# A change to a kernel

A Trainium2 kernel in Tile. Each change is traced through the code before it is run; then its result is given, and at the end why.

## The inputs

From the reference program:

~~~python
D_MODEL = 1024
BATCH = 1
SEQ = 256
DEPTH = 2
HEAD_DIM = 64
ROPE_DIM = HEAD_DIM // 4
ROPE_THETA = 500000.0
NORM_EPS = 1e-6
Q_BLOCK = 128
SCALE = HEAD_DIM ** -0.5
NEG = -1e30
FORCE = 1e9
NSA_HEADS = 5
CMP_BLOCK = 32
CMP_STRIDE = 16
CMP_HIDDEN = 128
SLC_BLOCK = 64
SLC_TOPN = 16
WIN = 512
DSA_HEADS = 5
IDX_HEADS = 8
IDX_DIM = 32
IDX_ROPE_DIM = IDX_DIM // 4
DSA_TOPK_MAX = 256
DIL_PAIRS = ((128, 1), (512, 4), (2048, 16))
DIL_HEADS_PER_GROUP = 2
DIL_HEADS = len(DIL_PAIRS) * DIL_HEADS_PER_GROUP
DIL_KEYS = DIL_PAIRS[0][0] // DIL_PAIRS[0][1] + 1
D_MIX = (NSA_HEADS + DSA_HEADS + DIL_HEADS) * HEAD_DIM
D_FF = 2816
CONV_WIDTH = 3
IN_SPLITS = (
    NSA_HEADS * HEAD_DIM,
    HEAD_DIM, HEAD_DIM,
    HEAD_DIM, HEAD_DIM,
    HEAD_DIM, HEAD_DIM,
    3 * NSA_HEADS,
    DSA_HEADS * HEAD_DIM, HEAD_DIM, HEAD_DIM,
    IDX_HEADS * IDX_DIM, IDX_DIM, IDX_HEADS,
    DIL_HEADS * HEAD_DIM, DIL_HEADS * HEAD_DIM, DIL_HEADS * HEAD_DIM,
)
def setup_inputs(seed: int = 0) -> dict:
    key = jax.random.key(seed)
    ks = jax.random.split(key, 13)
    nrm = lambda k, shape, scale: jax.random.normal(k, shape, jnp.float32) * scale
    return {
        'x': nrm(ks[0], (BATCH, SEQ, D_MODEL), 1.0),
        'norm1_g': 1.0 + nrm(ks[1], (DEPTH, D_MODEL), 0.01),
        'w_in': nrm(ks[2], (DEPTH, D_MODEL, D_IN), D_MODEL ** -0.5),
        'cmp_pos': nrm(ks[3], (DEPTH, 2, CMP_BLOCK, HEAD_DIM), 0.02),
        'cmp_w1': nrm(ks[4], (DEPTH, 2, CMP_BLOCK * HEAD_DIM, CMP_HIDDEN), (CMP_BLOCK * HEAD_DIM) ** -0.5),
        'cmp_w2': nrm(ks[5], (DEPTH, 2, CMP_HIDDEN, HEAD_DIM), CMP_HIDDEN ** -0.5),
        'w_out': nrm(ks[6], (DEPTH, D_MIX, D_MODEL), D_MIX ** -0.5),
        'norm2_g': 1.0 + nrm(ks[7], (DEPTH, D_MODEL), 0.01),
        'w_up': nrm(ks[8], (DEPTH, D_MODEL, 2 * D_FF), D_MODEL ** -0.5),
        'conv_w': nrm(ks[9], (DEPTH, CONV_WIDTH, D_FF), CONV_WIDTH ** -0.5),
        'conv_b': nrm(ks[10], (DEPTH, D_FF), 0.01),
        'w_down': nrm(ks[11], (DEPTH, D_FF, D_MODEL), D_FF ** -0.5),
        'final_g': 1.0 + nrm(ks[12], (D_MODEL,), 0.01),
    }
def setup_inputs(seed=0):
    import zlib
    import numpy as np
    out = dict(_drawn_inputs(seed))
    spreads = {}
    factors = {'norm1_g': 2.968, 'cmp_pos': 7.3, 'norm2_g': 3.979, 'conv_b': 5.569, 'final_g': 5.769}
    for name, (base, spread) in spreads.items():
        noise = np.random.default_rng([zlib.crc32(name.encode()), seed]).standard_normal(out[name].shape)
        drawn = base * np.exp(spread * noise) if base else spread * noise
        out[name] = __import__('jax').numpy.asarray(drawn.astype(out[name].dtype))
    for name, factor in factors.items():
        out[name] = (out[name] * factor).astype(out[name].dtype)
    return out
~~~

## The kernel

This version passes the check below. Parts that the changes do not touch are left out, as marked.

~~~python
import math
from contextlib import ExitStack, nullcontext
from functools import partial
from itertools import chain, zip_longest
import numpy as np
import concourse.bass as bass
import concourse.tile as tile
from concourse import mybir
from concourse._compat import with_exitstack
F32 = mybir.dt.float32
FR = mybir.dt.float32r
BF = mybir.dt.bfloat16
AF = mybir.ActivationFunctionType
OP = mybir.AluOpType
AX = mybir.AxisListType
L = 256
D = 1024
DEPTH = 2
DFF = 2816
NEG = -1e30
GONE = -3e38
LAG = 3
AHEAD = 5
NST, NHL = 5, 8
EPS = 1e-6
C_TAB, C_CB, C_M01, C_BLK, C_SEL, C_CAUS = 0, 96, 128, 160, 168, 184
CONSTS_W = C_CAUS + 128
B_CAUS, B_DIL = 0, 256
P_N2, P_CB, P_POS, P_CW = 0, 16, 60, 124
PARAMS_W = P_CW + 132
PIECES = ((0, 384), (384, 336), (1103, 360), (719, 384), (1463, 384), (1847, 384), (2231, 384))
W_IN = {c: sum(n for _, n in PIECES[:j]) for j, (c, n) in enumerate(PIECES)}
GROUPS = ((0, 1), (2, 3), (4,), (5, 6), (7,))
CONSTB_W = B_DIL + 6 * 128
def shape_constants():
    def rope(rot):
        inv = 1.0 / (500000.0 ** (np.arange(0, rot, 2, dtype=np.float32) / np.float32(rot)))
        ang = np.arange(L, dtype=np.float32)[:, None] * inv[None, :].astype(np.float32)
        c, s = np.cos(ang).astype(np.float32), np.sin(ang).astype(np.float32)
        return np.concatenate([c, c], 1), np.concatenate([s, -s], 1)
    ch, sh = rope(16)
    ci, si = rope(8)
    tab = np.concatenate([ch, sh, ci, si], 1).reshape(2, 128, 48).transpose(1, 0, 2)
    f = np.zeros((128, CONSTS_W), np.float32)
# ... lines 45 to 64 left out
def trunk(ctx, tc, x, xt, w_in, cmp_w1, cmp_w2, w_out, w_up, w_down, final_g, gains, params, eye, consts_f, consts_b, out):
    nc = tc.nc
    V, S, G, PE = nc.vector, nc.scalar, nc.gpsimd, nc.tensor
    keep = ctx.enter_context(tc.tile_pool(name="keep", bufs=1))
    wst = ctx.enter_context(tc.tile_pool(name="wst", bufs=1))
    act = ctx.enter_context(tc.tile_pool(name="act", bufs=1))
    def banks(es, *layout):
        pools = {r: es.enter_context(tc.tile_pool(name="ps_" + r, bufs=n, space=bass.MemoryType.PSUM,
                                                  reuse_waits="tile")) for r, n in layout}
        return lambda r: pools[r].tile([128, 512], F32, name="b" + r, tag=r)
    turn = [0]
    def evac(o, i):
        turn[0] += 1
        if turn[0] % 2:
            S.copy(o, i)
        else:
            V.tensor_copy(o, i)
    xr = keep.tile([128, 2, D], F32, name="xr")
    ident = keep.tile([128, 128], F32, name="ident")
    cola = keep.tile([128, 16], F32, name="cola")
    nc.scalar.dma_start(cola, gains)
    zero = keep.tile([128, 256], BF, name="zero")
    V.memset(zero, 0.0)
    warm = keep.tile([128, 2], F32, name="warm")
    V.memset(warm, 0.0)
    S.activation(warm, warm, AF.Exp)
    cf = keep.tile([128, CONSTS_W], F32, name="cf")
    cb = keep.tile([128, CONSTB_W], BF, name="cb")
    tab = cf[:, C_TAB:C_TAB + 96].rearrange("p (t c) -> p t c", t=2)
    cbias = cf[:, C_CB:C_CB + 32].rearrange("p (t n) -> p t n", t=2)
    cm01 = cf[:, C_M01:C_M01 + 32].rearrange("p (t n) -> p t n", t=2)
    blk = cf[:80, C_BLK:C_BLK + 5]
    sel = cf[:, C_SEL:C_SEL + 16]
    causf = cf[:, C_CAUS:C_CAUS + 128]
    causw = cb[:, B_CAUS:B_CAUS + 256]
    dilw = [cb[:, B_DIL + g * 256:B_DIL + (g + 1) * 256] for g in range(3)]
    neghalf = keep.tile([128, 2], F32, name="neghalf")
    V.memset(neghalf, -0.5)
    cols = keep.tile([128, PARAMS_W], F32, name="cols")
    gain1 = [cola[:, 8 * i:8 * i + 8] for i in range(DEPTH)]
    gain2 = [cols[:, P_N2 + 8 * i:P_N2 + 8 * i + 8] for i in range(DEPTH)]
    colp = cols[:, P_POS:P_POS + 64].rearrange("p (l c j) -> p l c j", l=DEPTH, c=2)
    def after(ins):
        return tc.issue_after(ins) if ins else nullcontext()
    def weight(src, a, n, then=None, behind=(None, None)):
        st = wst.tile([128, 1024], F32, name="st", tag="st", bufs=NST)
        hl = wst.tile([128, 2048], FR, name="hl", tag="hl", bufs=NHL)
        sv = st[:, :a * n].rearrange("p (a n) -> p a n", a=a)
        hv, lv = (hl[:, z:z + a * n].rearrange("p (a n) -> p a n", a=a) for z in (0, 1024))
        nc.sync.dma_start(st[:, :a * n], src)
        if then:
            then()
        with after(behind[0]):
            S.copy(hv, sv)
        with after(behind[1]):
            V.tensor_sub(lv, sv, hv.bitcast(F32))
        return hv, lv
    def piece(w, o, p, n):
        return w[o:o + p * n].rearrange("(p n) -> p n", n=n)
    def w_in_chunk(i, c0, n, then=(None,) * 4, behind=(None, None)):
        w = piece(w_in[i], W_IN[c0] * D, 4 * 128, 2 * n)
        return [weight(w[h * 128:(h + 1) * 128], 2, n, then[h], behind) for h in range(4)]
    def rms(ss, name):
        ms = keep.tile([128, 2], F32, name=name + "m", tag="ms", bufs=2)
        r = keep.tile([128, 2], F32, name=name, tag="rstd", bufs=2)
        G.tensor_add(ms, ss[:, :, 0], ss[:, :, 1])
        G.tensor_scalar(ms, ms, 1.0 / D, EPS, op0=OP.mult, op1=OP.add)
        G.tensor_tensor(r, ms, neghalf, op=OP.pow)
        return r
    def sumsq(ss, t, n):
        junk = keep.tile([128, 512], BF, name="junk", tag="junk", bufs=1)
        return S.activation(junk, xr[:, t, n * 512:(n + 1) * 512], AF.Square, accum_out=ss[:, t, n:n + 1])
    def new_ssq():
        return keep.tile([128, 2, 2], F32, name="ssq", tag="ssq", bufs=2)
    def transposed(bank, src, gain, hi, lo, k0, nk, role="t"):
        b = bank(role)
        for j in range(nk):
            for t in range(2):
                PE.transpose(b[:, j * 256 + t * 128:j * 256 + (t + 1) * 128],
                             src[:, t, (k0 + j) * 128:(k0 + j + 1) * 128], ident)
        h, l = (z[k0 // 4][:, k0 % 4:k0 % 4 + nk, :] for z in (hi, lo))
        for j in range(nk):
            g = gain[:, k0 + j:k0 + j + 1]
            bj = b[:, j * 256:(j + 1) * 256]
            l0 = S.activation(h[:, j, :], bj, AF.Copy, scale=g)
            l1 = V.scalar_tensor_tensor(l[:, j, :], bj, g, h[:, j, :].bitcast(F32), op0=OP.mult, op1=OP.subtract)
        return l0, l1
    def act_half():
        z = act.tile([128, 4, 2, L], FR, name="ahl", tag="ahl", bufs=3)
        return z[:, :, 0, :], z[:, :, 1, :], z
    def act_pair():
        return tuple(zip(act_half(), act_half()))
    def mm3(b, ahi, alo, whi, wlo, first, last):
        PE.matmul(b, ahi, whi, start=first, stop=False)
        PE.matmul(b, ahi, wlo, start=False, stop=False)
        return PE.matmul(b, alo, whi, start=False, stop=last)
    for i in range(DEPTH):
        with ExitStack() as es:
            if i == 0:
                bank = banks(es, ("t", 2), ("d", 2), ("s", 2), ("o", 2))
            else:
                bank = banks(es, ("d", 2), ("s", 2), ("t", 2), ("o", 2))
            pj = es.enter_context(tc.tile_pool(name="pj", bufs=1, reuse_waits="tile"))
            tmp = es.enter_context(tc.tile_pool(name="tmp", bufs=2, reuse_waits="tile"))
            w2 = pj.tile([128, 2, 64], F32, name="w2")
            first = second = None
            if i == 0:
                def idle(n):
                    b = bank("d")
                    for j in range(n):
                        PE.matmul(b[:, :256], zero[:, 0:128], zero, start=j == 0, stop=j == n - 1)
                idle(20)
                xq = [tmp.tile([128, 2, L], F32, name="xq", tag="P", bufs=5) for _ in range(4)]
                nc.sync.dma_start(xq[0].rearrange("p k t -> p (k t)"), xt[0])
                ssq = new_ssq()
                hhi, hlo, hhl = act_pair()
                first, second = [], []
                def later_loads(j):
                    if j < 3:
                        nc.sync.dma_start(xq[j + 1].rearrange("p k t -> p (k t)"), xt[j + 1])
                    elif j == 3:
                        nc.sync.dma_start(ident, eye)
                    elif j == 5:
                        for t in range(2):
                            nc.sync.dma_start(xr[:, t, :], x[0, t * 128:(t + 1) * 128, :])
                    elif j == 7:
                        nc.sync.dma_start(cf, consts_f)
                for j in range(8):
                    if j < 4:
                        for b in range(2):
                            k = 2 * j + b
                            g, h = gain1[0][:, k:k + 1], hhi[k // 4][:, k % 4, :]
                            S.activation(h, xq[j][:, b], AF.Copy, scale=g)
                            V.scalar_tensor_tensor(hlo[k // 4][:, k % 4, :], xq[j][:, b], g, h.bitcast(F32),
                                                   op0=OP.mult, op1=OP.subtract)
                    c, n = PIECES[j // 4]
                    w = piece(w_in[0], W_IN[c] * D, 4 * 128, 2 * n)[j % 4 * 128:(j % 4 + 1) * 128]
                    (first, second)[j // 4].append(weight(w, 2, n, partial(later_loads, j)))
            rstd = None
            rs8, rs16, rsh = (pj.tile([128, 2], F32, name=f"rs{j}") for j in range(3))
            def squares():
                for t in range(2):
                    sumsq(ssq, t, 0)
                    junk = pj.tile([128, 512], BF, name="junkv", tag="selb")
                    xs = xr[:, t, 512:D]
                    V.scalar_tensor_tensor(junk, xs, 1.0, xs, op0=OP.mult, op1=OP.mult, accum_out=ssq[:, t, 1:2])
            def scales():
                nonlocal rstd
                rstd = rms(ssq, "rstd")
                for r, f in ((rs8, -0.125), (rs16, 0.0625), (rsh, 0.5)):
                    last = G.tensor_scalar(r, rstd, f, None, op0=OP.mult)
                with after(last.ins):
                    if i == 0:
                        nc.gpsimd.dma_start(cols, params)
                    nc.gpsimd.dma_start(w2, cmp_w2[i].rearrange("h (c d) -> h c d", c=2))
                    if i == 0:
                        nc.gpsimd.dma_start(cb, consts_b)
            def project(c0, n, done, wh=None, role="d", lag=LAG):
                wh = wh or w_in_chunk(i, c0, n)
                bs = [bank(role), bank(role)]
                for half in range(4):
                    for t in range(2):
                        for k in range(2):
                            kk = half * 2 + k
                            q = slice(t * 128, (t + 1) * 128)
                            newest[0] = mm3(bs[t][:, :n], hhi[kk // 4][:, kk % 4, q], hlo[kk // 4][:, kk % 4, q],
                                wh[half][0][:, k, :], wh[half][1][:, k, :], kk == 0, kk == 7)
                        yield
                for t in range(2):
                    f = done(t, bs[t])
                    if f:
                        later.append([lag + t, f])
                yield
            dense, later, newest = [], [], [None]
            def fill(n=1000):
                while n and (dense or later):
                    n -= 1
                    for e in later:
                        e[0] -= 1
                    while later and later[0][0] <= 0:
                        later.pop(0)[1]()
                    while dense:
                        try:
                            next(dense[0])
                            break
                        except StopIteration:
                            dense.pop(0)
            def a_put(o, b, r, t):
                S.activation(o, b, AF.Copy, scale=r[:, t:t + 1])
            def v_put(o, b, r, t):
                V.tensor_scalar(o, b, r[:, t:t + 1], None, op0=OP.mult)
            def rope(src, dst, hw, t, e=None, twice=False):
                e = e or G
                o = 0 if hw == 8 else 32
                n = list(src.shape[:-1]) + [2 * hw]
                x1 = [slice(None)] * (len(n) - 1)
                cs, sn = tab[:, t, o:o + 2 * hw], tab[:, t, o + 2 * hw:o + 4 * hw]
                for _ in range(len(n) - 2):
                    cs, sn = cs[:, None], sn[:, None]
                p = tmp.tile(n, F32, name="rp", tag="rp")
                q = tmp.tile(n, F32, name="rq", tag="rq")
                at = lambda z, a, b: z[tuple(x1 + [slice(a, b)])]
                e.tensor_mul(p, at(src, 0, 2 * hw), cs.to_broadcast(n))
                e.tensor_mul(q, at(src, 0, 2 * hw), sn.to_broadcast(n))
                for a, b in ((0, hw), (hw, 0)):
                    u, v = at(p, a, a + hw), at(q, b, b + hw)
                    d = dst[..., a:a + hw]
                    if twice:
                        u, v = (z[:, :, None, :].to_broadcast(list(d.shape)) for z in (u, v))
                    e.tensor_add(d, u, v)
            def heads(ap, nh, d=64):
                return ap.rearrange("p (h d) -> p h d", h=nh, d=d)
            def turned(ins):
                b = bank("t")
                for j, src in enumerate(ins):
                    PE.transpose(b[:, j * 128:(j + 1) * 128], src, ident)
                return heads(b, 4, 128)[:, :len(ins), :]
            def scores(groups, qk):
                bs = [bank("s") for _ in groups]
                for j in range(max(map(len, groups))):
                    for b, segs in zip(bs, groups):
                        for t, h, o, nk in segs[j:j + 1]:
                            qa, ka = qk(t, h, nk)
                            PE.matmul(b[:, o:o + nk], qa, ka, start=True, stop=True)
                return bs
            def softmax_group(b, P, segs, mask, nm, den, col):
                for t, h, o, nk in segs:
                    c = slice(col(t, h), col(t, h) + 1)
                    V.tensor_tensor_reduce(P[:, o:o + nk], b[:, o:o + nk], mask(t, h), 1.0, 3e38, op0=OP.add,
                                           op1=OP.min, accum_out=nm[:, c])
                    S.activation(P[:, o:o + nk], P[:, o:o + nk], AF.Exp, bias=nm[:, c], scale=-1.0,
                                 accum_out=den[:, c])
            def split(o, src):
                S.copy(o[0], src)
                V.tensor_sub(o[1], src, o[0].bitcast(F32))
            def turn_P(P, n, tag="T"):
                b = bank("t")
                for j in range(n):
                    PE.transpose(b[:, j * 128:(j + 1) * 128], P[:, j * 128:(j + 1) * 128], ident)
                T = tmp.tile([128, 4, 128], F32, name="T", tag=tag, bufs={"T": 4, "P": 5}[tag])
                evac(T[:, :n, :], heads(b, 4, 128)[:, :n, :])
                return T
            def in_a_row(todo):
                last = None
                for product in chain(*zip_longest(*todo)):
                    if product:
                        with after(last):
                            last = product().ins
# ... lines 313 to 318 left out
                def product(t, hs, mv, j, nb):
                    c, p = hs[0] // 2, 64 - 64 * (hs[0] % 2)
                    return PE.matmul(acc[c // 2][p:p + 64, c % 2:c % 2 + len(hs), t, :], vv[:, 2, j, :], mv,
                                     start=t == 1 and j == 0, stop=t == 0)
# ... lines 323 to 328 left out
            def slot(t, h):
                return (h // 2, h % 2) if h < 4 or t else (2, 1)
            def pairs(src, t):
                o = 256 if t else 192
                return [src[:, 0:128], src[:, 128:256], src[:, o:o + 128]]
            def runs_of(segs):
                r = []
                for t, h, o, nk in segs:
                    if r and r[-1][0] == t and r[-1][1][0] // 4 == h // 4:
                        r[-1][1].append(h)
                    else:
                        r.append((t, [h], o, nk // 128))
                return r
            m0 = act_half()[:2]
            vv = pj.tile([128, 3, 2, 64], F32, name="vv")
            PI = pj.tile([128, 2, 360], F32, name="PI")
            def put_i(t, b):
                a_put(PI[:, t, 64:352], b[:, 64:352], rstd, t)
                a_put(vv[:, 2, t, :], b[:, 0:64], rstd, t)
                v_put(PI[:, t, 352:360], b[:, 352:360], rs16, t)
                rope(heads(PI[:, t, 64:352], 9, 32), heads(PI[:, t, 64:352], 9, 32), 4, t)
            ik = pj.tile([128, L], FR, name="ik")
            selb = pj.tile([128, 2, 256], BF, name="selb", tag="selb")
            def indexer_keys():
                kd = tmp.tile([128, 2, 4, 32], F32, name="kd", tag="Q", bufs=3)
                S.copy(kd, PI[:, :, None, 320:352].to_broadcast([128, 2, 4, 32]))
                b = bank("t")
                for t in range(2):
                    PE.transpose(b[:, t * 128:(t + 1) * 128], kd[:, t].rearrange("p a d -> p (a d)"), ident)
                S.copy(ik, b[:, :256])
                for p in (32, 96):
                    V.tensor_sub(ik[p:p + 32, :], b[p:p + 32, :256], ik[p:p + 32, :].bitcast(F32))
                yield
            def indexer(t):
                nk = 128 * (t + 1)
                per = 512 // nk
                acc = pj.tile([128, nk], F32, name=f"acc{t}")
# ... lines 366 to 368 left out
                for g in range(2):
                    qd = tmp.tile([128, 4, 4, 32], F32, name="qd", tag="Q", bufs=3)
# ... lines 371 to 375 left out
                    iq = tmp.tile([128, 512], FR, name="iq", tag="iq", bufs=1)
                    S.copy(iq, b)
                    V.tensor_sub(iq[64:128, :], b[64:128, :], iq[64:128, :].bitcast(F32))
                    for h0 in range(0, 4, per):
                        b = bank("s")
                        for j in range(per):
                            PE.matmul(b[:, j * nk:(j + 1) * nk], iq[:, (h0 + j) * 128:(h0 + j + 1) * 128], ik[:, :nk],
                                      start=True, stop=True)
                        r = tmp.tile([128, 512], F32, name="rel", tag="Q", bufs=3)
                        S.activation(r, b, AF.Relu)
                        for j in range(per):
                            h = 352 + 4 * g + h0 + j
                            V.scalar_tensor_tensor(acc, r[:, j * nk:(j + 1) * nk], PI[:, t, h:h + 1], acc,
                                                   op0=OP.mult, op1=OP.add)
                        yield
                for k in range(8):
                    m8 = tmp.tile([128, 8], F32, name="m8", tag="m8")
                    V.max(m8, acc)
                    V.match_replace(acc, m8, acc, GONE)
                    if k % 2:
                        yield
                V.tensor_scalar(selb[:, t, :nk], acc, GONE, -NEG, op0=OP.not_equal, op1=OP.mult)
                V.tensor_tensor(selb[:, t, nk - 128:nk], selb[:, t, nk - 128:nk], causw[:, 128:256], op=OP.max)
            qbT = pj.tile([128, 2, 4, 128], F32, name="qbT")
            kbT = qbT[:, :, 3, :]
            def put_b(t, b):
                PB = tmp.tile([128, 448], F32, name="PB", tag="PX")
                a_put(PB[:, 0:320], b[:, 0:320], rs8, t)
                v_put(heads(PB[:, 320:448], 2), b[:, None, 320:384].to_broadcast([128, 2, 64]), rstd, t)
                rope(heads(PB, 7), heads(PB, 7), 8, t)
                return lambda: evac(qbT[:, t], turned(pairs(PB, t) + [PB[:, 320:448]]))
            PA = pj.tile([128, 2, 512], F32, name="PA", tag="PA")
            qcT = pj.tile([128, 2, 3, 128], F32, name="qcT", tag="qcT")
            qrT = pj.tile([128, 2, 5, 128], FR, name="qrT", tag="qrT")
            def put_a0(t, b):
                QR = tmp.tile([128, 5, 2, 64], F32, name="QR", tag="PX")
                a_put(QR, heads(b[:, 0:320], 5)[:, :, None, :].to_broadcast([128, 5, 2, 64]), rs8, t)
                v_put(PA[:, t, 0:320], b[:, 0:320], rs8, t)
                v_put(PA[:, t, 320:512].rearrange("p (a d) -> p a d", d=64)[:, 0:3:2, :],
                      b[:, None, 320:384].to_broadcast([128, 2, 64]), rstd, t)
                rope(QR[:, :, 0], QR, 8, t, V, twice=True)
                def rest():
                    evac(qcT[:, t], turned(pairs(PA[:, t], t)))
                    for h, n in ((0, 3), (3, 2)):
                        b = turned([QR[:, h + j].rearrange("p a d -> p (a d)") for j in range(n)])
                        d = qrT[:, t, h:h + n, :]
                        S.copy(d, b)
                        V.tensor_sub(d[64:128], b[64:128], d[64:128].bitcast(F32))
                return rest
            PV = pj.tile([128, 2, 256], F32, name="PV")
            ksw = pj.tile([128, 2, 2, 2, 128], FR, name="ksw")
            gate = pj.tile([128, 2, 15], F32, name="gate")
            u2 = [pj.tile([128, 128], F32, name=f"u2{c}") for c in range(2)]
            def put_a1(t, b):
                v_put(PA[:, t, 384:448], b[:, 0:64], rstd, t)
                ab = b[:, 64:320].rearrange("p (a c d) -> p a c d", a=2, c=2)
                pv = PV[:, t].rearrange("p (a c d) -> p a c d", a=2, c=2)
                a_put(pv, ab[:, :, 0:1, :].to_broadcast([128, 2, 2, 64]), rstd, t)
                rope(pv, pv, 8, t, V)
                a_put(vv[:, 0:2, t, :], ab[:, :, 1, :], rstd, t)
                S.activation(gate[:, t], b[:, 320:335], AF.Tanh, scale=rsh[:, t:t + 1])
                def rest():
                    b = turned([PA[:, t, 320:448], PA[:, t, 384:512], PV[:, t, 0:128], PV[:, t, 128:256]])
                    for c in range(2):
                        for p in range(2):
                            q = slice(64 * p, 64 * p + 64)
                            V.tensor_copy(u2[c][q, t * 64:(t + 1) * 64], b[q, (c + p) % 2, p::2])
                    split([ksw[:, z, :, t, :] for z in range(2)], b[:, 2:4, :])
                return rest
            qT = pj.tile([128, 2, 3, 128], F32, name="qdT")
            kT = pj.tile([128, 3, 2, 128], F32, name="kdT")
            vd = pj.tile([128, 2, 384], F32, name="vd")
            def put_qk(r, dst):
                def put(t, b):
                    P_ = tmp.tile([128, 384], F32, name="PC", tag="PX")
                    a_put(P_, b[:, :384], r(), t)
                    rope(heads(P_, 6), heads(P_, 6), 8, t)
                    return lambda: evac(dst(t), turned([P_[:, a * 128:(a + 1) * 128] for a in range(3)]))
                return put
            dense += [project(0, 384, put_a0, first, lag=LAG + 3 * (i == 0)),
                      project(384, 336, put_a1, second, role="s", lag=LAG + 2 * (i == 0)),
                      project(1103, 360, put_i),
                      project(719, 384, put_b),
                      project(1463, 384, put_qk(lambda: rs8, lambda t: qT[:, t])),
                      project(1847, 384, put_qk(lambda: rstd, lambda t: kT[:, :, t, :])),
                      project(2231, 384, lambda t, b: a_put(vd[:, t, :], b[:, :384], rstd, t))]
            if i == 0:
                squares()
            scales()
            fill(18 + AHEAD + 2 * (i == 0))
            V.tensor_scalar(gate, gate, 0.5, 0.5, op0=OP.mult, op1=OP.add)
            gt = gate.rearrange("p t (h c) -> p t h c", c=3)
            oa = []
            def accumulator():
                return [bank("o").rearrange("p (c t q) -> p c t q", c=2, t=2) for _ in range(2)]
            def compressed():
                raw2 = []
                for c in range(2):
                    r = pj.tile([128, 17, 16], F32, name=f"raw{c}", tag=f"raw{c}")
                    G.memset(r[:, 0:16, 15], 0.0)
                    G.memset(r[:, 16], 0.0)
                    V.tensor_tensor(r[:, 0:16, 0:15],
                                    bass.AP(tensor=u2[c].tensor, offset=u2[c].offset,
                                            ap=[u2[c].ap[0], [1, 16], [8, 15]]),
                                    colp[:, i, c, :, None].to_broadcast([128, 16, 15]), op=OP.add)
                    raw2.append(r.rearrange("p j n -> p (j n)"))
                hs_ = []
                for c in range(2):
                    w1 = wst.tile([128, 16, 128], F32, name="w1", tag="hl", bufs=NHL)
                    nc.sync.dma_start(w1.rearrange("p j h -> p (j h)"), cmp_w1[i, c])
                    hb = bank("o")
# ... lines 487 to 490 left out
                    o = tmp.tile([128, 128], F32, name="hsum", tag="hsum")
# ... lines 492 to 494 left out
                for c in range(2):
                    PE.matmul(hb[:, c * 16:(c + 1) * 16], hs_[c], sel, start=True, stop=True)
                yield
                hx = pj.tile([128, 32], F32, name="hx")
                V.tensor_copy(hx, hb[:, :32])
                h3 = pj.tile([128, 32], F32, name="h3")
                V.tensor_mul(h3, hx, hx)
                V.tensor_scalar(h3, h3, 0.044715, 1.0, op0=OP.mult, op1=OP.add)
                V.tensor_mul(h3, h3, hx)
                S.activation(h3, h3, AF.Tanh, scale=math.sqrt(2.0 / math.pi))
                V.tensor_scalar(hx, hx, 0.5, None, op0=OP.mult)
                hid = pj.tile([128, 2, 16], F32, name="hid")
                V.scalar_tensor_tensor(hid.rearrange("p c n -> p (c n)"), h3, 1.0, hx, op0=OP.add, op1=OP.mult)
                vb = bank("o")
                w2k = pj.tile([128, 2, 64], F32, name="w2k")
                G.tensor_copy(w2k, w2[:, 0, None, :].to_broadcast([128, 2, 64]))
                PE.matmul(vb[:, 0:16], w2k.rearrange("p a d -> p (a d)"), hid[:, 0, :], start=True, stop=True)
                hr = pj.tile([128, 5, 16], F32, name="hr")
                V.tensor_copy(hr, hid[:, 1, None, :].to_broadcast([128, 5, 16]))
                PE.matmul(vb[:80, 64:128], hr.rearrange("p h n -> p (h n)"), w2[:, 1, :], start=True, stop=True)
                kbd = pj.tile([128, 2, 16], F32, name="kbd")
                V.memset(kbd, 0.0)
                V.tensor_copy(kbd[0:64, 0, :], vb[0:64, 0:16])
                V.tensor_copy(kbd[64:128, 1, :], vb[64:128, 0:16])
                vbd = pj.tile([80, 5, 64], F32, name="vbd")
                V.tensor_tensor(vbd, vb[:80, None, 64:128].to_broadcast([80, 5, 64]),
                                blk[:, :, None].to_broadcast([80, 5, 64]), op=OP.mult)
                yield
                sb = bank("s")
                for t in range(2):
                    for h2 in range(3):
                        o = t * 80 + h2 * 32
                        k2 = kbd.rearrange("p a n -> p (a n)") if h2 < 2 else kbd[:, slot(t, 4)[1], :]
                        PE.matmul(sb[:, o:o + k2.shape[1]], qcT[:, t, h2, :], k2, start=True, stop=True)
                sc = pj.tile([128, 2, 5, 16], F32, name="sc")
                V.tensor_tensor(sc, sb[:, :160].rearrange("p (t h n) -> p t h n", t=2, h=5),
                                cbias[:, :, None, :].to_broadcast([128, 2, 5, 16]), op=OP.add)
                cm = pj.tile([128, 2, 5], F32, name="cm")
                V.tensor_reduce(cm, sc, axis=AX.X, op=OP.min)
                V.tensor_tensor(sc, sc, cm[:, :, :, None].to_broadcast([128, 2, 5, 16]), op=OP.subtract)
                S.activation(sc, sc, AF.Exp, scale=-1.0)
                V.tensor_tensor(sc, sc, cm01[:, :, None, :].to_broadcast([128, 2, 5, 16]), op=OP.mult)
                cden = pj.tile([128, 2, 5], F32, name="cden")
                V.tensor_reduce(cden, sc, axis=AX.X, op=OP.add)
                V.tensor_scalar(cden, cden, 1e-30, None, op0=OP.max)
                cfac = pj.tile([128, 2, 5], F32, name="cfac")
                V.reciprocal(cfac, cden)
                V.tensor_mul(cfac, cfac, gt[:, :, :, 0])
                V.tensor_tensor(sc, sc, cfac[:, :, :, None].to_broadcast([128, 2, 5, 16]), op=OP.mult)
                yield
                pcT = pj.tile([80, 2, 128], F32, name="pcT")
# ... lines 546 to 550 left out
                for c in range(3):
                    w = vbd.rearrange("p h d -> p (h d)")[:, c * 128:min(c * 128 + 128, 320)]
                    PE.matmul(oa[0][c // 2][:w.shape[1], c % 2].rearrange("p t c -> p (t c)"), w,
                              pcT.rearrange("p t c -> p (t c)"), start=c != 1, stop=False)
                yield
            def caus_bias(t, h):
                return causw[:, 0 if t else 128:256]
            def indexed(acc):
                nm = pj.tile([128, 12], F32, name="nm")
                den, rec = (pj.tile([128, 4, 3], F32, name=z) for z in ("den", "rec"))
                def qk(t, h, nk):
                    j, p = slot(t, h)
                    return qbT[64 * p:64 * p + 64, t, j, :], kbT[64 * p:64 * p + 64, :nk // 128, :]
                def part(ps):
                    values_t([(segs, turn_P(P, sum(z[3] for z in segs) // 128)) for segs, P in ps], acc)
                ready = []
                for g, segs in enumerate(G5):
# ... lines 568 to 570 left out
                    P = tmp.tile([128, 512], F32, name="P", tag="P", bufs=5)
                    softmax_group(bs[g % 2], P, segs, lambda t, h: selb[:, t, :128 * (t + 1)], nm,
                                  den.rearrange("p g j -> p (g j)"), lambda t, h: at[t, h])
                    n = len(segs)
                    V.reciprocal(rec[:, g, :n], den[:, g, :n])
                    for j, (t, h, o, nk) in enumerate(segs):
                        V.tensor_scalar(P[:, o:o + nk], P[:, o:o + nk], rec[:, g, j:j + 1], None, op0=OP.mult)
                    yield
                    ready.append((segs, P))
# ... lines 580 to 584 left out
            def both():
                nm, den, rec = (pj.tile([128, 8, 4], F32, name=z) for z in ("nms", "dens", "recs"))
                GN = [[(1, 0)], [(1, 1)], [(1, 2)], [(1, 3)], [(1, 4)], [(0, 4)], [(0, 0), (0, 1)], [(0, 2), (0, 3)]]
                ready = []
                def values():
# ... lines 590 to 597 left out
                    def product(t, h, j, mv):
                        return PE.matmul(oa[0][h // 4][64 * (h % 2):64 * (h % 2) + 64, h // 2 % 2, t, :],
                                         vv[:, j // (t + 1), j % (t + 1), :], mv, start=False,
                                         stop=(t, h, j) in ((0, 0, 1), (0, 1, 1), (1, 4, 3)))
                    in_a_row([[partial(product, *r) for r in z] for z in todo[::-1]])
                    yield
                for g, segs in enumerate(GN):
                    b = bank("s")
                    P = tmp.tile([128, 512], F32, name="P", tag="P", bufs=5)
                    for x, (t, h) in enumerate(segs):
                        for z in range(2):
                            if t:
                                o, k = b, ksw[:, z].rearrange("p a t c -> p (a t c)")
                            else:
                                o, k = heads(b[:, x * 256:x * 256 + 256], 2, 128), ksw[:, z, :, 0, :]
                            PE.matmul(o, qrT[:, t, h, :], k, start=z == 0, stop=z == 1)
                    n = 0
                    for x, (t, h) in enumerate(segs):
                        for a in range(2):
                            nk = 128 * (t + 1)
                            o = slice(x * 256 + a * nk, x * 256 + (a + 1) * nk)
                            V.tensor_tensor_reduce(P[:, o], b[:, o], caus_bias(t, h), 1.0, 3e38, op0=OP.add,
                                                   op1=OP.min, accum_out=nm[:, g, n:n + 1])
                            S.activation(P[:, o], P[:, o], AF.Exp, bias=nm[:, g, n:n + 1], scale=-1.0,
                                         accum_out=den[:, g, n:n + 1])
                            n += 1
                    V.reciprocal(rec[:, g, :n], den[:, g, :n])
                    t, h = segs[0]
                    V.tensor_mul(rec[:, g, :n].rearrange("p (h c) -> p h c", c=2),
                                 rec[:, g, :n].rearrange("p (h c) -> p h c", c=2), gt[:, t, h:h + n // 2, 1:3])
                    for k in range(n):
                        o = slice(k * 128 * (t + 1), (k + 1) * 128 * (t + 1))
                        V.tensor_scalar(P[:, o], P[:, o], rec[:, g, k:k + 1], None, op0=OP.mult)
                    ready.append((segs, P))
                    yield
                    if g % 4 == 3:
                        yield from values()
            xs_ = chain(compressed(), both())
            ys_ = chain(indexer_keys(), indexer(1), indexer(0))
            for n, _ in enumerate(xs_):
                fill(2)
                if n:
                    next(ys_, None)
            for _ in ys_:
                fill(1)
            split([z[:, 0:2, :] for z in m0], oa[0][0].rearrange("p c t q -> p c (t q)"))
            split([z[0:64, 2, :] for z in m0], oa[0][1][0:64, 0].rearrange("p t q -> p (t q)"))
            ob = accumulator()
            for _ in indexed(ob):
                fill(1)
            fill()
            m1 = act_half()[:2]
            ob = [o.rearrange("p c t q -> p c (t q)") for o in ob]
            split([z[64:128, 2:4, :] for z in m0], ob[0][64:128])
# ... lines 652 to 656 left out
            def out_part(*groups):
                ks = sum(groups, ())
                for n in range(2):
                    bs, ws = [bank("d"), bank("d")], {}
                    def products(t, g):
                        q = slice(t * 128, (t + 1) * 128)
                        for k in g:
                            mm3(bs[t], mhi[k // 4][:, k % 4, q], mlo[k // 4][:, k % 4, q], ws[g][0][:, k - g[0]],
                                ws[g][1][:, k - g[0]], k == ks[0], k == ks[-1])
                    for g in groups:
                        ws[g] = weight(piece(w_out[i], (8 * n + g[0]) * 128 * 512, 128, len(g) * 512), len(g), 512)
                        if g in groups[:-2]:
                            for t in range(2):
                                products(t, g)
                            yield
                    for t in range(2):
                        for g in groups[-2:]:
                            products(t, g)
                        xs = xr[:, t, n * 512:(n + 1) * 512]
                        V.tensor_tensor(xs, bs[t], xs, op=OP.add)
                        yield
            dense.append(out_part(*GROUPS[:3]))
            nm = pj.tile([128, 12], F32, name="nmd")
            den = pj.tile([128, 12], F32, name="dend")
            ob = accumulator()
            Pd = [pj.tile([128, 2, 384], F32, name=f"Pd{g}", tag=z) for g, z in enumerate(("PA", "qcT", "qrT"))]
            def qk(t, h, nk):
                p = 64 * (h % 2)
                return qT[p:p + 64, t, h // 2, :], kT[p:p + 64, h // 2, :nk // 128, :]
            def dil_bias(t, h):
                return dilw[h // 2][:, 0 if t else 128:256]
            for g in range(3):
                two = [[(0, h, 0, 128), (1, h, 128, 256)] for h in (2 * g, 2 * g + 1)]
# ... lines 690 to 692 left out
            mm_ = pj.tile([128, 2, 2], F32, name="mmd")
            V.tensor_reduce(mm_, nm4, axis=AX.X, op=OP.min)
            fac = pj.tile([128, 2, 3, 2], F32, name="facd")
# ... lines 696 to 698 left out
            zz = pj.tile([128, 2, 3, 2], F32, name="zz")
            V.tensor_mul(zz, fac, den.rearrange("p (t g h) -> p t g h", t=2, g=3))
            zs = pj.tile([128, 2, 2], F32, name="zs")
            V.tensor_reduce(zs, zz.rearrange("p t g h -> p t h g"), axis=AX.X, op=OP.add)
            V.reciprocal(zs, zs)
            V.tensor_tensor(fac, fac, zs[:, :, None, :].to_broadcast([128, 2, 3, 2]), op=OP.mult)
            fill(1)
            Ts = []
            for g in range(3):
                for p in range(2):
                    for t, z in ((0, slice(0, 128)), (1, slice(128, 384))):
                        x, r = Pd[g][:, p, z], fac[:, t, g, p:p + 1]
                        if t:
                            S.activation(x, x, AF.Copy, scale=r)
                        else:
                            V.tensor_scalar(x, x, r, None, op0=OP.mult)
                Ts.append([turn_P(Pd[g][:, p], 3, "TP"[(2 * g + p) // 4]) for p in range(2)])
            def product(g, p, j):
                h = 2 * g + p
                return PE.matmul(ob[g // 2][64 * p:64 * p + 64, g % 2, j:2, :], vd[:, j, h * 64:(h + 1) * 64],
                                 Ts[g][p][:, 2 * j:2 + j, :], start=j == 0, stop=j == 1)
# ... lines 720 to 722 left out
            split([z[:, 3, :] for z in m1], ob[1][:, 0])
            fill()
            dense.append(out_part(*GROUPS[3:]))
            fill(2)
            hhi, hlo, hhl = act_pair()
            def half2(n):
                for k0 in (0, 2):
                    last = transposed(bank, xr, gain2[i], hhi, hlo, 4 * n + k0, 2)
                for t in range(2):
                    sumsq(ssq, t, n)
                return [z.ins for z in last]
            ready = half2(0)
            fill()
            half2(1)
            rstd = rms(ssq, "rstd2")
            R = keep.tile([128, 2, L], F32, name="R", tag="R", bufs=1)
            b = bank("t")
            for t in range(2):
                PE.matmul(b[:, t * 128:(t + 1) * 128], rstd[:, t:t + 1].to_broadcast([128, 128]), ident,
                          start=True, stop=True)
            S.copy(R[:, 0, :], b[:, :256])
            G.tensor_copy(R[:, 1, :], R[:, 0, :])
            R = R.rearrange("p a c -> p (a c)")
        with ExitStack() as es:
            order = ("n0", "n1", "u0", "u1") if i == 0 else ("n0", "u0", "n1", "u1")
            bank = banks(es, *((r, 2) for r in order))
            mp = es.enter_context(tc.tile_pool(name="mp", bufs=2, reuse_waits="tile"))
            dn = {}
            NF = DFF // 256
            hs = {}
            def up(f):
                wh = {}
                for au, h in ((0, 0), (1, 0), (0, 1), (1, 1)) if f == 0 else ((0, 0), (0, 1), (1, 0), (1, 1)):
                    wh[au, h] = weight(w_up[i, f, au, h], 4, 256, behind=ready if (f, h) == (0, 1) else (None, None))
                wd = [weight(w_down[i, (2 * f + s) * 128:(2 * f + s + 1) * 128, :], 1, 1024) for s in range(2)]
                order = [(au, s, range(8)) for au in range(2) for s in range(2)]
                if f == 0:
                    order = [(au, s, ks) for ks in (range(4), range(4, 8)) for s in range(2) for au in range(2)]
                bs, sums = {}, [mp.tile([128, 2, L], F32, name=n, tag=n) for n in ("sa", "su")]
                for au, s, ks in order:
# ... lines 763 to 770 left out
                    if ks[-1] == 7:
                        cross = mp.tile([128, L], F32, name="cross", tag="cross", bufs=4)
                        S.copy(cross, o[:, L:])
                        V.tensor_tensor(sums[au][:, s], o[:, :L], cross, op=OP.add)
                        if s == 1 and au == 0:
                            a = mp.tile([128, 512], F32, name="a", tag="a")
                            V.tensor_mul(a, sums[0].rearrange("p s t -> p (s t)"), R)
                c = mp.tile([128, 512], F32, name="c", tag="c")
# ... lines 779 to 786 left out
                th = mp.tile([128, 512], F32, name="th", tag="th")
# ... lines 788 to 790 left out
                u = mp.tile([128, 2, L], F32, name="u", tag="u")
                h_hi = mp.tile([128, 2, L], FR, name="h_hi", tag="h_hi")
                h_lo = mp.tile([128, 2, L], FR, name="h_lo", tag="h_lo")
# ... lines 794 to 801 left out
            def down(fs, which, part=slice(0, 512), into=None):
                for n, t in which:
                    f1 = NF - 3 if i == DEPTH - 1 and (n, t) == (1, 1) and into is None else NF - 1
                    for f in fs:
                        h_hi, h_lo, wd = hs[f]
                        for s in range(2):
                            wh, wl = wd[s]
                            q, c = slice(t * 128, (t + 1) * 128), slice(n * 512 + part.start, n * 512 + part.stop)
                            mm3(dn[n, t] if into is None else into, h_hi[:, s, q], h_lo[:, s, q], wh[:, 0, c], wl[:, 0, c],
                                f == (0 if into is None else fs[0]) and s == 0, f == f1 and s == 1)
            def add(n, t, part=slice(0, 512), b=None):
                xs = xr[:, t, n * 512 + part.start:n * 512 + part.stop]
                V.tensor_tensor(xs, dn[n, t] if b is None else b, xs, op=OP.add)
                return xs
# ... lines 816 to 839 left out
            fg = wst.tile([128, D], F32, name="fg", tag="st", bufs=NST)
            nc.gpsimd.dma_start(fg, bass.AP(tensor=final_g.tensor, offset=final_g.offset, ap=[[0, 128], [1, D]]))
            add(1, 1)
            for t in range(2):
                m = [keep.tile([128, 1], F32, name=f"fin{j}{t}") for j in range(3)]
                sq = keep.tile([128, 3], F32, name=f"fins{t}")
                r = keep.tile([128, 1], F32, name=f"finr{t}")
                y = mp.tile([128, D], F32, name="y", tag="y", bufs=2)
                pieces = [(0, 0, 512), (1, 0, 512)] if t == 0 else [(0, 0, 512), (1, 0, 256), (1, 256, 512)]
                for j, (n, a, b) in enumerate(pieces):
# ... lines 850 to 854 left out
                    junk = keep.tile([128, 512], BF, name="junk", tag="junk", bufs=1)
# ... lines 856 to 888 left out
def kernel(**inputs):
# ... lines 890 to 896 left out
    for name, a in given:
        arrays[f"in_{name}_dram"] = a
        args.append(nc.dram_tensor(f"in_{name}_dram", a.shape, mybir.dt.from_np(a.dtype), kind="ExternalInput").ap())
    args.append(nc.dram_tensor("out_0_dram", (1, L, D), F32, kind="ExternalOutput").ap())
# ... lines 901 to 905 left out
~~~

## The check

Each version is built for the chip and then run in the instruction-level simulator with its race detector on. The run must end, and the outputs must be finite and agree with the reference within bounds. A version can fail by a data race, a semaphore race, a deadlock, NaN or inf, wrong values, a read of memory that it has not written, or a refusal by the build. The simulator fills memory that was never written with NaN and refuses most reads of bytes that still belong to an earlier tile. Tile gives a tile its slot at its first write; tiles of one tag take their slots in the order in which the code first writes them, while other ready work may be reordered; a deadlock over slots is found when the kernel is built.

## Change 1, to the kernel above

~~~diff
--- before.py
+++ after.py
@@ -106,7 +106,7 @@
     colp = cols[:, P_POS:P_POS + 64].rearrange("p (l c j) -> p l c j", l=DEPTH, c=2)
     def after(ins):
         return tc.issue_after(ins) if ins else nullcontext()
-    def weight(src, a, n, then=None, behind=(None, None)):
+    def weight(src, a, n, then=None, behind=(None, None), summed=False):
         st = wst.tile([128, 1024], F32, name="st", tag="st", bufs=NST)
         hl = wst.tile([128, 2048], FR, name="hl", tag="hl", bufs=NHL)
         sv = st[:, :a * n].rearrange("p (a n) -> p a n", a=a)
@@ -116,6 +116,10 @@
             then()
         with after(behind[0]):
             S.copy(hv, sv)
+        if summed:
+            S.activation(lv, sv, AF.Copy, scale=-1.0)
+            nc.gpsimd.dma_start(hl[:, 1024:1024 + a * n].bitcast(F32), st[:, :a * n], accum_op=OP.add)
+            return hv, lv
         with after(behind[1]):
             V.tensor_sub(lv, sv, hv.bitcast(F32))
         return hv, lv
@@ -123,7 +127,7 @@
         return w[o:o + p * n].rearrange("(p n) -> p n", n=n)
     def w_in_chunk(i, c0, n, then=(None,) * 4, behind=(None, None)):
         w = piece(w_in[i], W_IN[c0] * D, 4 * 128, 2 * n)
-        return [weight(w[h * 128:(h + 1) * 128], 2, n, then[h], behind) for h in range(4)]
+        return [weight(w[h * 128:(h + 1) * 128], 2, n, then[h], behind, c0 > 1103 or c0 == 719) for h in range(4)]
     def rms(ss, name):
         ms = keep.tile([128, 2], F32, name=name + "m", tag="ms", bufs=2)
         r = keep.tile([128, 2], F32, name=name, tag="rstd", bufs=2)
@@ -413,7 +417,7 @@
                 v_put(PA[:, t, 0:320], b[:, 0:320], rs8, t)
                 v_put(PA[:, t, 320:512].rearrange("p (a d) -> p a d", d=64)[:, 0:3:2, :],
                       b[:, None, 320:384].to_broadcast([128, 2, 64]), rstd, t)
-                rope(QR[:, :, 0], QR, 8, t, V, twice=True)
+                rope(QR[:, :, 0], QR, 8, t, V if i else G, twice=True)
                 def rest():
                     evac(qcT[:, t], turned(pairs(PA[:, t], t)))
                     for h, n in ((0, 3), (3, 2)):
@@ -431,7 +435,7 @@
                 ab = b[:, 64:320].rearrange("p (a c d) -> p a c d", a=2, c=2)
                 pv = PV[:, t].rearrange("p (a c d) -> p a c d", a=2, c=2)
                 a_put(pv, ab[:, :, 0:1, :].to_broadcast([128, 2, 2, 64]), rstd, t)
-                rope(pv, pv, 8, t, V)
+                rope(pv, pv, 8, t, V if i else G)
                 a_put(vv[:, 0:2, t, :], ab[:, :, 1, :], rstd, t)
                 S.activation(gate[:, t], b[:, 320:335], AF.Tanh, scale=rsh[:, t:t + 1])
                 def rest():
@@ -452,8 +456,8 @@
                     rope(heads(P_, 6), heads(P_, 6), 8, t)
                     return lambda: evac(dst(t), turned([P_[:, a * 128:(a + 1) * 128] for a in range(3)]))
                 return put
-            dense += [project(0, 384, put_a0, first, lag=LAG + 3 * (i == 0)),
-                      project(384, 336, put_a1, second, role="s", lag=LAG + 2 * (i == 0)),
+            dense += [project(0, 384, put_a0, first, lag=LAG + 2 * (i == 0)),
+                      project(384, 336, put_a1, second, role="s", lag=LAG + (i == 0)),
                       project(1103, 360, put_i),
                       project(719, 384, put_b),
                       project(1463, 384, put_qk(lambda: rs8, lambda t: qT[:, t])),
@@ -462,7 +466,7 @@
             if i == 0:
                 squares()
             scales()
-            fill(18 + AHEAD + 2 * (i == 0))
+            fill(18 + AHEAD + (i == 0))
             V.tensor_scalar(gate, gate, 0.5, 0.5, op0=OP.mult, op1=OP.add)
             gt = gate.rearrange("p t (h c) -> p t h c", c=3)
             oa = []
@@ -627,7 +631,10 @@
                                  rec[:, g, :n].rearrange("p (h c) -> p h c", c=2), gt[:, t, h:h + n // 2, 1:3])
                     for k in range(n):
                         o = slice(k * 128 * (t + 1), (k + 1) * 128 * (t + 1))
-                        V.tensor_scalar(P[:, o], P[:, o], rec[:, g, k:k + 1], None, op0=OP.mult)
+                        if k % 2:
+                            S.activation(P[:, o], P[:, o], AF.Copy, scale=rec[:, g, k:k + 1])
+                        else:
+                            V.tensor_scalar(P[:, o], P[:, o], rec[:, g, k:k + 1], None, op0=OP.mult)
                     ready.append((segs, P))
                     yield
                     if g % 4 == 3:
~~~

### Trace

1. The hunks, in order.
   - `weight` gains `summed=False`. No memory is touched.
   - With `summed`, `lv` (columns 1024 to 1024+a*n of `hl`) is written by ScalarE with scale -1.0. A gpsimd DMA then adds `st` into those bytes, and the `V.tensor_sub` is skipped. Tags `st` (5 slots) and `hl` (8 slots).
   - `w_in_chunk` sets the flag for c0 in {719, 1463, 1847, 2231}.
   - `put_a0`: the rope on `QR` moves to G for i = 0. Tags `rp`, `rq`, `PX`.
   - `put_a1`: the rope on `PV` moves to G for i = 0.
   - Lags for i = 0: 6 becomes 5 and 5 becomes 4.
   - The `fill` before `gate` goes from 25 to 24 for i = 0.
   - `both`: odd k is scaled by ScalarE instead of VectorE, in place in `P`.

2. Arithmetic of the summed path. `S.copy(hv, sv)` writes round(w) into an FR tile. `S.activation(lv, sv, AF.Copy, scale=-1.0)` writes round(-w). Multiplication by -1 is exact, so with a sign-symmetric rounding this is -hi. The DMA adds w, giving w - hi, the same number that `V.tensor_sub(lv, sv, hv.bitcast(F32))` gave. Is anything lost because the DMA does not round? The difference of an fp32 value and its rounded form carries only the low mantissa bits, so it is short. Any residue below the FR width would be a second-order term. Values hold.

3. Legality of the DMA. The Trainium skill's DMA page allows accumulation during a DMA only from GpSimd, and this one is on `nc.gpsimd`. That page also says a float32r destination always casts; the `.bitcast(F32)` makes both sides F32, so no cast is mixed in. The shapes are `hl[:, 1024:1792]` and `st[:, :768]` for n = 384, both [128, 768]. All four flagged chunks have n = 384. Each destination element is named once, the partition is dim 0, and the last dim is contiguous. Both sides are SBUF.

4. Could the FR matmul refuse bytes last written through an F32 view? In the other printed places, FR operands of matmuls are written through an FR output. The Trainium skill does not say whether a check requires that, so this remains a build risk without a line that proves it.

5. Ordering of the accumulate. The DMA page warns that nothing holds the bytes between its read and its write. The accesses to those bytes are the ScalarE write before it, the DMA, and the `mm3` reads of `wlo` after it. All go through the same tile `hl`, so the dependency tracking puts the DMA behind the activation (write after write) and the matmuls behind the DMA. `st` is written by the sync DMA, read by two ScalarE instructions and the gpsimd DMA, and its slot is released only after all three. No second accumulate names the same bytes: the next user of the slot waits for the release. No race is found.

6. Who reads `lv` early? `project` calls `w_in_chunk` and only then issues `mm3`, so the DMA precedes them in the code. `return hv, lv` still returns the FR views of the same bytes. All 768 columns that `lv` exposes are first written by the activation, so the accumulate does not read NaN.

7. Slots and deadlock. At i = 0, `first` and `second` take 8 `hl` slots. `project(1103)` starts at step 19, after the matmuls of `first`, and its four tiles take those slots. `project(719)` starts at step 28 and takes those of `second`. For chunk 719 the G queue then holds four DMAs, each waiting on the ScalarE write of its own tile. That write waits on an `hl` slot freed by matmuls earlier in the code. Do those matmuls wait on a later G instruction? They need weights, `hhi`/`hlo`, and banks "d" or "s", which are emptied by `a_put` and `v_put` on ACT and DVE. The transposes among them need ropes placed earlier in the code. Every edge points backwards, so no cycle appears. For `st`, the readers of each `weight` tile are issued inside its own `weight` call, so five slots turn over.

8. G ropes for i = 0. `QR[:, :, 0]` is [128,5,64], and `p`, `q` are [128,5,16]. `d` is [128,5,2,8], with `u`, `v` broadcast to the same shape: partition plus three free dims. For `pv` the shape is [128,2,2,64], `p` is [128,2,2,16], and `cs` has two added axes, giving [128,1,1,16] before the broadcast. Operands are `QR`, `PV`, `tab`, `rp`, `rq`, all SBUF, so the rule that GpSimd cannot touch PSUM is kept. The skill's GPSIMD page warns that consecutive Pool instructions are no barrier between cores; here each core reads only partitions it wrote itself, and the tracking still covers the dependency. Both products are formed before the in-place adds. `cf`, which holds `tab`, is loaded in `later_loads(7)`, before the ropes.

9. The lag counts at i = 0. One project takes 9 steps: 8 yields in the matmul loop and one after `done`. Project 0 pushes [5] and [6] at step 9, which fire at steps 14 and 15. Project 1 pushes [4] and [5] at step 18. They fire at 22 and 23. The fill runs 24 steps, so `u2`, `ksw`, `qcT` and `qrT` are all issued before `compressed()`. `gate` is written at step 18, before the `V.tensor_scalar(gate, ...)`. For i = 1 the numbers are unchanged: fires at 21 and 22 with 23 steps.

10. Is `PI` ready for `indexer_keys`? `put_i` runs at step 27. After the 24 steps, the first item of `xs_` is followed by steps 25 and 26 with no `ys_` call, because n = 0. The second item is followed by steps 27 and 28, and only then `next(ys_)`. `PI` is therefore written first. The i = 1 case starts one step later still, with 24, 25, 26, 27, and also meets step 27.

11. `qbT` for `indexed`. Project 719 finishes at step 36 and its rests fire at 39 and 40. `compressed` prints four yields and `both` yields at least eight times, so at least 24 more steps follow, passing 40 before `indexed(ob)`. The `PX` tag has two slots: `QR` ends at 15 and the first `PB` comes at 36. It fits.

12. `both`. n is 2 for t = 1 and 4 for t = 0. Odd k on ScalarE covers slices disjoint from the even ones. `scale=rec[:, g, k:k + 1]` is a [128,1] F32 operand, legal per partition, written by the reciprocal and the `gt` multiply before. The readers in `values` are partly left out, but they read `P` through the tile, so both writers are tracked. ScalarE in-place use with equal input and output slices is element by element.

13. Weighing. No race, missing write, step-count fault or slot cycle was found. The riskiest new access is the accumulating DMA into `hl[:, 1024:1024 + a * n].bitcast(F32)`. Its order is closed by the activation on `lv` before it and by `mm3` reading the same tile after it. What remains is a possible refusal by the build of FR operands written through an F32 view, on which the Trainium skill does not speak. The forecast is a pass.

Verdict before the run: it passes the check (chance of passing: 77 in 100).

### Result

The version passed the check. It also gave the right result on a Trainium2 chip.

## Why change 1 passed

A near version read memory that it had not written, or went out of bounds:

~~~text
RuntimeError: Attempt to read data for sbuf tensor u20_204 (id: 54) accessed memory that's partially uninitialized
~~~

From that version to this one:

~~~diff
--- before.py
+++ after.py
@@ -457,6 +457,6 @@
                     return lambda: evac(dst(t), turned([P_[:, a * 128:(a + 1) * 128] for a in range(3)]))
                 return put
-            dense += [project(0, 384, put_a0, first, lag=LAG + 3 * (i == 0)),
-                      project(384, 336, put_a1, second, role="s", lag=LAG + 2 * (i == 0)),
+            dense += [project(0, 384, put_a0, first, lag=LAG + 2 * (i == 0)),
+                      project(384, 336, put_a1, second, role="s", lag=LAG + (i == 0)),
                       project(1103, 360, put_i),
                       project(719, 384, put_b),
@@ -467,5 +467,5 @@
                 squares()
             scales()
-            fill(18 + AHEAD)
+            fill(18 + AHEAD + (i == 0))
             V.tensor_scalar(gate, gate, 0.5, 0.5, op0=OP.mult, op1=OP.add)
             gt = gate.rearrange("p t (h c) -> p t h c", c=3)
~~~

The place most easily broken is the step count before `compressed()`, because its first part reads `u2[c]` and only `put_a1`'s delayed `rest` writes it.

Each `project` takes 9 steps of `fill`, so the second ends at step 18 and appends `[lag + t, f]`. In this version, at i = 0, `lag=LAG + (i == 0)` is 4. The two rests fire at steps 22 and 23, inside `fill(18 + AHEAD + (i == 0))`, which is 24 steps. At i = 1 they fire at 21 and 22 of 23.

The near version had `LAG + 2 * (i == 0)`, that is 5, so its rests were due at 23 and 24, while `fill(18 + AHEAD)` ran 23. The t = 1 rest was not yet issued. Columns 64 to 127 of `u2[c]` had no writer when `compressed()` issued its strided read, and Tile cannot order a read behind a write that comes later in the code. The message names `u20_204`, which is `name=f"u2{c}"` with c = 0, and calls it partially uninitialized, which matches half the columns.

The kernel before the change also had lag 5 but ran 25 steps. The rule comes from the code; the message confirms it.

The accumulating DMA is ordered through tile `hl`: ScalarE's `lv` write, then the DMA, then the `mm3` reads.

The trace in hindsight. Step 9 decided it; its 22 and 23 against 24 recount correctly.

Step 7: "takes those of `second`" is false. Two `w1` tiles of tag `hl` are written between chunks 1103 and 719, so only two of `second`'s four slots are left for 719's four tiles; the edges still point backwards.

Step 10: "starts one step later still" is false. i = 1 starts at step 24 against 25, one earlier; step 27 is still met.

Step 12: "4 for t = 0" is false for `[(0, 4)]`, where n is 2.

Step 2 assumed sign-symmetric rounding, and step 12 leaned on the partly left-out `values`. The result settles step 4's doubt for this DMA: the build accepts these FR operands, last written by the gpsimd DMA from `st` through `.bitcast(F32)`, and the chip run gave right values.

To carry over. When a change alters the lag of deferred writers or the number of scheduler steps run before a consumer, recount for each layer the step at which the last deferred write is issued, and require it to fall within the steps run before the first read.
